# A change to a kernel

A Trainium2 kernel in Tile. Each change is traced through the code before it is run; then its result is given, and at the end why.

## The inputs

From the reference program:

~~~python
D_MODEL = 1024
BATCH = 1
SEQ = 2048
DEPTH = 1
MIX_WIDTH = D_MODEL
SB_WIDTH = D_MODEL // 2
SB_HEADS = 8
SB_HEAD_DIM = SB_WIDTH // SB_HEADS
POOL_WIDTH = MIX_WIDTH - SB_WIDTH
POOL_WINDOWS = (2, 4, 8, 16)
POOL_GROUPS = len(POOL_WINDOWS)
POOL_GROUP_DIM = POOL_WIDTH // POOL_GROUPS
IN_WIDTH = 3 * SB_WIDTH + POOL_WIDTH
D_FF = -(-8 * D_MODEL // (3 * 256)) * 256
Q_BLOCK = 128
N_MOD = 6
EPS = 1e-6
kernel_name = "hybrid_stickbreak_pool_block"
_drawn_inputs = setup_inputs
def setup_inputs(seed: int = 0) -> dict:
    key = jax.random.key(seed)
    ks = jax.random.split(key, 16)
    f32 = jnp.float32
    def nrm(k, shape, fan_in):
        return jax.random.normal(k, shape, f32) * fan_in ** -0.5
    def gain(k):
        return 1.0 + 0.05 * jax.random.normal(k, (DEPTH, D_MODEL), f32)
    return {
        "x": jax.random.normal(ks[0], (BATCH, SEQ, D_MODEL), f32),
        "c": jax.random.normal(ks[1], (BATCH, D_MODEL), f32),
        "w_cond": nrm(ks[2], (DEPTH, D_MODEL, N_MOD * D_MODEL), D_MODEL),
        "b_cond": 0.01 * jax.random.normal(ks[3], (DEPTH, N_MOD * D_MODEL), f32),
        "g_mix_pre": gain(ks[4]),
        "g_mix_post": gain(ks[5]),
        "w_in": nrm(ks[6], (DEPTH, D_MODEL, IN_WIDTH), D_MODEL),
        "w_pool": nrm(ks[7], (DEPTH, POOL_GROUPS, POOL_GROUP_DIM, POOL_GROUP_DIM), POOL_GROUP_DIM),
        "pool_scale": 1.0 + 0.1 * jax.random.normal(ks[8], (DEPTH, POOL_WIDTH), f32),
        "w_out": nrm(ks[9], (DEPTH, MIX_WIDTH, D_MODEL), MIX_WIDTH),
        "g_ffn_pre": gain(ks[10]),
        "g_ffn_post": gain(ks[11]),
        "w_gate": nrm(ks[12], (DEPTH, D_MODEL, D_FF), D_MODEL),
        "w_up": nrm(ks[13], (DEPTH, D_MODEL, D_FF), D_MODEL),
        "w_down": nrm(ks[14], (DEPTH, D_FF, D_MODEL), D_FF),
    }
def setup_inputs(seed=0):
    import zlib
    import numpy as np
    out = dict(_drawn_inputs(seed))
    spreads = {}
    factors = {'b_cond': 3.724}
    for name, (base, spread) in spreads.items():
        noise = np.random.default_rng([zlib.crc32(name.encode()), seed]).standard_normal(out[name].shape)
        drawn = base * np.exp(spread * noise) if base else spread * noise
        out[name] = __import__('jax').numpy.asarray(drawn.astype(out[name].dtype))
    for name, factor in factors.items():
        out[name] = (out[name] * factor).astype(out[name].dtype)
    return out
~~~

## The kernel

This version passes the check below. Parts that the changes do not touch are left out, as marked.

~~~python
from contextlib import ExitStack
import concourse.bass as bass
import concourse.tile as tile
from concourse import mybir
from concourse.masks import make_identity
from concourse._compat import with_exitstack
F32 = mybir.dt.float32
F32R = mybir.dt.float32r
AF = mybir.ActivationFunctionType
ALU = mybir.AluOpType
ET = mybir.EngineType
PSUM = bass.MemoryType.PSUM
DRAM = bass.MemoryType.DRAM
P = 128
S = 2048
D = 1024
KC = D // P
HEADS = 8
DH = 64
SBW = 512
NG = 4
DFF = 2816
NF = DFF // P
TB = 512
NTB = S // TB
NT = S // P
EPS = 1e-6
NEG = -1e30
YGAP = 3
LAG = 2
OFF = 7
ZB, WB = 3, 2
RB = 5
FT = {"sr": 4, "p1": 1, "u2": 2, "u3": 2, "u4": 1, "cu": 2, "s": 6, "gs": 3, "tr": 4, "gf": 1}
LA, HELD = 2, 4
@with_exitstack
def block_kernel(ctx, tc, x, c, w_cond, b_cond, g_mix_pre, g_mix_post, w_in, w_pool,
                 pool_scale, w_out, g_ffn_pre, g_ffn_post, w_gate, w_up, w_down, out):
    nc = tc.nc
    xf = x[0]
    of = out[0]
# ... lines 42 to 44 left out
    def raw(ap):
        return ap.bitcast(F32)
    def split(hi, lo, src, low=nc.vector):
        nc.scalar.copy(hi, src)
        low.tensor_tensor(lo, src, raw(hi), ALU.subtract)
    def rows(w):
        return w.rearrange("(kc p) n -> p kc n", p=P)
    def mm3(ps, terms, first=True, last=True):
        n = len(terms)
        for i, ((lh, ll), (rh, rl)) in enumerate(terms):
            nc.tensor.matmul(ps, lh, rh, start=first and i == 0, stop=False)
            nc.tensor.matmul(ps, lh, rl, start=False, stop=False)
            nc.tensor.matmul(ps, ll, rh, start=False, stop=last and i == n - 1)
    def open_pool(stack, name, bufs=1, side=None):
        kw = {"side": side} if side else {}
        return stack.enter_context(tc.tile_pool(name=name, bufs=bufs, reuse_waits="tile", **kw))
    dram = ctx.enter_context(tc.tile_pool(name="dram", bufs=1, space=DRAM))
    const = ctx.enter_context(tc.tile_pool(name="const", bufs=1))
    def dt(name, shape):
        return dram.tile(shape, F32, tag=name, name=name)
    qd = [[dt(f"qd{i}_{tb}", [2, P, TB]) for tb in range(NTB)] for i in range(4)]
    kd = [[dt(f"kd{i}_{tb}", [2, P, TB]) for tb in range(NTB)] for i in range(4)]
    vd = [dt(f"vd{i}", [TB, HEADS, P]) for i in range(NTB)]
    mtd = [dt(f"mtd{i}", [KC, P, TB]) for i in range(NTB)]
    x1d = [dt(f"x1d{i}", [P, D]) for i in range(NT)]
    h2d = [dt(f"h2d{i}", [P, KC, P]) for i in range(NT)]
    ga = [{n: dt(f"ga{sb}{n}", [P, NF // 2, TB]) for n in ("a11", "a12", "s1", "s2", "s3", "s4", "a22")} for sb in range(2)]
    f0d = [dt(f"f0d{i}", [P, TB]) for i in range(4)]
    td = {n: dt(f"td{n}", [P, NF // 2, TB]) for n in ("t1", "t2", "t3", "t4")}
    gmd = dt("gmd", [P, D])
    gfd = dt("gfd", [P, D])
    ident = const.tile([P, P], F32, tag="ident", name="ident")
    make_identity(nc, ident)
    mhalf = const.tile([P, 1], F32, tag="mhalf", name="mhalf")
    nc.vector.memset(mhalf, -0.5)
    mods = {n: const.tile([P, KC], F32, tag=n, name=n) for n in ("am", "bm", "af", "bf")}
    fx = None
    def ft(tag, name, shape=(P, TB)):
        return fx.tile(list(shape), F32, tag=tag, bufs=FT[tag], name=name)
    def rstd_of(pool, ss, name):
        v = pool.tile([P, 1], F32, tag="rs_v", bufs=2, name=f"{name}_v")
        nc.vector.tensor_scalar(v, ss, 1.0 / D, EPS, ALU.mult, ALU.add)
        r = pool.tile([P, 1], F32, tag="rs_r", bufs=2, name=f"{name}_r")
        nc.gpsimd.tensor_tensor(r, v, mhalf, ALU.pow)
        return r
    def modulated_t(pool, new_ps, xs, a, b, name):
        for half in range(2):
# ... lines 92 to 95 left out
            h32 = ft("tr", f"{name}_h{half}", (P, 4, P)) if pool is fx else pool.tile([P, 4, P], F32, tag="h32", bufs=4, name=f"{name}_h{half}")
# ... lines 97 to 107 left out
    order.enter_context(tc.manual_schedule(engines={ET.PE, ET.Activation, ET.DVE, ET.Pool}))
    psp = ph1.enter_context(tc.tile_pool(name="ps1", bufs=2, space=PSUM, reuse_waits="tile"))
# ... lines 110 to 112 left out
    def psum(tag, bufs, name):
        return psp.tile([P, TB], F32, tag=tag, bufs=bufs, name=name)
    turn = [0]
    def mm_ps(name, alone=False):
        turn[0] += 1
        return z_ps(name) if turn[0] % 2 and not alone else psum("mm", 1, name)
# ... lines 119 to 121 left out
    ident_r = c1.tile([P, P], F32R, tag="ident_r", name="ident_r")
    nc.vector.tensor_copy(ident_r, ident)
    ones = c1.tile([P, P], F32, tag="ones", name="ones")
    nc.vector.memset(ones, 1.0)
    neg32 = c1.tile([P, P], F32, tag="neg32", name="neg32")
# ... lines 127 to 129 left out
    neg_r = c1.tile([P, P], F32R, tag="neg_r", name="neg_r")
    nc.vector.tensor_copy(neg_r, neg32)
    rcnt = c1.tile([P, 16], F32, tag="rcnt", name="rcnt")
    for j in range(16):
        nc.gpsimd.memset(rcnt[:, j:j + 1], 1.0 / (j + 1))
    colv = c1.tile([P, 68], F32, tag="colv", name="colv")
    cs = c1.tile([P, KC], F32, tag="cs", name="cs")
    wp = [(c1.tile([P, P], F32R, tag=f"wph{g}", name=f"wph{g}"),
           c1.tile([P, P], F32R, tag=f"wpl{g}", name=f"wpl{g}")) for g in range(NG)]
    halo = [c1.tile([P, 16], F32, tag=f"halo{g}", name=f"halo{g}") for g in range(NG)]
    hts = ExitStack()
# ... lines 141 to 149 left out
    c_sb = cond.tile([P, KC], F32, tag="c", bufs=1, name="c_sb")
    nc.sync.dma_start(c_sb, c[0].rearrange("(p kc) -> p kc", p=P))
    vrows = cond.tile([P, P], F32, tag="vrows", bufs=1, name="vrows")
# ... lines 153 to 162 left out
    def cond_step(acc, part, kc):
        wc = cond.tile([P, D], F32, tag="wc", bufs=4, name=f"wc{part}_{kc}")
        nc.sync.dma_start(wc, wc_rows[:, kc, part * D:(part + 1) * D])
        if kc == 0:
            nc.vector.tensor_scalar_mul(acc, wc, cs[:, 0:1])
        elif part > 1 and kc % 2:
            nc.scalar.mul(wc, wc, cs[:, kc:kc + 1])
            nc.gpsimd.tensor_tensor(acc, acc, wc, ALU.add)
        else:
            nc.vector.scalar_tensor_tensor(acc, wc, cs[:, kc:kc + 1], acc, ALU.mult, ALU.add)
    def new_acc(part):
        return cond.tile([P, D], F32, tag="acc", bufs=2, name=f"acc{part}")
    def column_part(acc, part, dst):
        ps = t_ps(f"cp{part}")
        for kc in range(KC):
            nc.tensor.matmul(ps[:, kc:kc + 1], acc[:, kc * P:(kc + 1) * P], ones[:, 0:1],
                             start=True, stop=True)
        nc.vector.tensor_tensor(dst, ps[:, 0:KC], colv[:, part * KC:(part + 1) * KC], ALU.add)
    def scale_part(acc, part, dst, g0):
        column_part(acc, part, dst)
        nc.vector.scalar_tensor_tensor(dst, dst, 1.0, colv[:, g0:g0 + KC], ALU.add, ALU.mult)
    def gate_part(acc, part, g_post, dst):
        g = cond.tile([1, D], F32, tag="grow", bufs=1, name=f"gr{part}")
        nc.sync.dma_start(g, g_post)
        b = cond.tile([1, D], F32, tag="brow", bufs=1, name=f"br{part}")
        nc.sync.dma_start(b, b_cond[:, part * D:(part + 1) * D])
        o = cond.tile([P, D], F32, tag="wc", bufs=4, name=f"go{part}")
        for half in range(2):
# ... lines 191 to 213 left out
    def normed_rows(tb, j, xs=None):
        t0 = tb * TB + j * P
        xt = tokp.tile([P, D], F32, tag="xt", name=f"xt{tb}_{j}")
        nc.sync.dma_start(xt, xf[t0:t0 + P, :])
        if xs is None:
            xs = tokp.tile([P, D], F32, tag="xs", name=f"xs{tb}_{j}")
        ss = tokp.tile([P, 1], F32, tag="ss", name=f"ss{tb}_{j}")
        nc.scalar.activation(xs, xt, AF.Square, accum_out=ss)
        r = rstd_of(tokp, ss, f"x{tb}_{j}")
        nc.vector.tensor_scalar_mul(xs, xt, r)
        return xs
    def new_tokens(tb):
        pool = {0: ha, 1: hc, 2: hb, 3: ha}[tb]
        ht[tb] = (pool.tile([P, KC, TB], F32R, tag="hi", name=f"hth{tb}"),
                  pool.tile([P, KC, TB], F32R, tag="lo", name=f"htl{tb}"))
    def put_tokens(tb, j, xs):
        hi, lo = ht[tb]
        cols = slice(j * P, (j + 1) * P)
        for kcs, h32 in modulated_t(tokp, t_ps, xs, mods["am"], mods["bm"], f"x{tb}_{j}"):
            eng = nc.gpsimd if kcs.start == 0 else nc.vector
            def low(h=hi[:, kcs, cols], l=lo[:, kcs, cols], src=h32, eng=eng):
                nc.scalar.copy(h, src)
                eng.tensor_tensor(l, src, raw(h), ALU.subtract)
# ... lines 237 to 240 left out
        if j == 3:
            lows.pop(0)()
    def token_ops(tb, into=None):
        new_tokens(tb)
        xs = normed_rows(tb, 0, into and into[0])
        yield
        for j in range(4):
            nxt = normed_rows(tb, j + 1, into and into[j + 1]) if j < 3 else None
            yield from put_tokens(tb, j, xs)
            xs = nxt
    def store_qk(tb, ps, dst, name):
        eh = wst.tile([P, TB], F32R, tag="eh", bufs=1, name=f"{name}_{tb}h")
        el = wst.tile([P, TB], F32R, tag="el", bufs=1, name=f"{name}_{tb}l")
        split(eh, el, ps)
        nc.sync.dma_start(dst[tb][0], raw(eh))
        nc.sync.dma_start(dst[tb][1], raw(el))
    def pool_ops(tb, ps, g):
        win = 2 << g
        u = up.tile([P, 16 + TB], F32, tag="u", name=f"u{g}_{tb}")
        def take():
            nc.scalar.copy(u[:, 16:], ps)
            nc.gpsimd.tensor_copy(u[:, 0:16], halo[g])
            nc.gpsimd.tensor_copy(halo[g], u[:, TB:TB + 16])
        yield take
        prev, step, ahead, n = u, 1, 1, 0
        while step < win:
            cur = up.tile([P, 16 + TB], F32, tag=f"us{n % 2}", name=f"us{g}_{tb}_{step}")
# ... lines 268 to 270 left out
        m = up.tile([P, TB], F32, tag="um", name=f"um{g}_{tb}")
        def mean():
            nc.vector.scalar_tensor_tensor(m, prev[:, 16:], 1.0 / win, u[:, 16:], ALU.mult, ALU.subtract)
            if tb == 0:
                first = up.tile([P, 16], F32, tag="uf", name=f"uf{g}")
                nc.vector.tensor_tensor(first[:, 0:win], prev[:, 16:16 + win], rcnt[:, 0:win], ALU.mult)
                nc.vector.tensor_tensor(m[:, 0:win], first[:, 0:win], u[:, 16:16 + win], ALU.subtract)
        yield mean
        mh = up.tile([P, TB], F32R, tag="umh", name=f"umh{g}_{tb}")
        ml = up.tile([P, TB], F32R, tag="uml", name=f"uml{g}_{tb}")
        yield lambda: split(mh, ml, m)
        def finish():
            py = t_ps(f"y{g}_{tb}")
            mm3(py, [(wp[g], (mh, ml))])
            y = up.tile([P, TB], F32, tag="um", name=f"uy{g}_{tb}")
            nc.vector.tensor_scalar_mul(y, py, colv[:, 64 + g:65 + g])
            nc.sync.dma_start(mtd[tb][4 + g], y)
        yield finish
    small, urgent, delayed = [], [], []
# ... lines 290 to 307 left out
    def chunk_load(chunk, th):
        kind, m = chunk
        nm = f"w{kind}{m}_{th}"
        w32 = wst.tile([P, KC, P], F32, tag="w32", name=f"{nm}_32")
        n0 = base[kind] + m * P
        nc.sync.dma_start(w32, rows(w_in)[:, :, n0:n0 + P])
        return (w32, wst.tile([P, KC, P], F32R, tag="wh", name=f"{nm}_h"),
                wst.tile([P, KC, P], F32R, tag="wl", name=f"{nm}_l"))
    def chunk_split(c, part):
        ks = slice(2 * part, 2 * part + 2)
        split(c[1][:, ks, :], c[2][:, ks, :], c[0][:, ks, :], nc.gpsimd)
# ... lines 319 to 360 left out
    def store_v(tb, j, ps, pool):
        ve = pool.tile([P, HEADS, 2, DH], F32R, tag="ve", bufs=1, name=f"ve{tb}_{j}")
        split(ve[:, :, 0, :], ve[:, :, 1, :], ps.rearrange("p (h d) -> p h d", d=DH))
        nc.sync.dma_start(vd[tb][j * P:(j + 1) * P], raw(ve.rearrange("p h l d -> p h (l d)")))
    def drain_small():
        while small or urgent or delayed:
            run_small()
    def weave(main, sides):
        for n, _ in enumerate(main):
            for ops, first, every in sides:
                if n >= first and (n - first) % every == 0:
                    next(ops, None)
        for ops, _, _ in sides:
            for _ in ops:
                pass
    def rest_of_cond_ops():
        for op in rest_of_cond():
            op()
            yield
    chunks = [("u", g) for g in range(NG)] + [(kind, hp) for hp in range(4) for kind in "qk"]
    early = [hb.tile([P, 4, D], F32, tag=tag, name=f"early_{tag}") for tag in ("hi", "lo")]
# ... lines 382 to 397 left out
        for _ in put_tokens(0, j, ready[j]):
            pass
    for g in range(NG):
        w32 = cond.tile([P, P], F32, tag="wp32", name=f"wp32_{g}")
# ... lines 402 to 408 left out
    def v_weight_ops():
        condst.close()
        pool = open_pool(pro, "wv", bufs=2, side="right")
        wvs.extend((pool, pool.tile([P, KC, SBW], F32R, tag="wvh", bufs=1, name="wvh"),
                    pool.tile([P, KC, SBW], F32R, tag="wvl", bufs=1, name="wvl")))
        for j in range(4):
            cols = slice(j * P, (j + 1) * P)
            w32 = pool.tile([P, KC, P], F32, tag="wv32", bufs=1, name=f"wv32_{j}")
# ... lines 417 to 430 left out
    def block_loads(h, tb):
        hp, j = h // 2, h % 2
        r = slice(j * DH, (j + 1) * DH)
        kt = att.tile([P, TB], F32R, tag="kt", bufs=6, name=f"kt{h}_{tb}")
        vt = att.tile([P, 4, P], F32R, tag="vt", bufs=6, name=f"vt{h}_{tb}")
        kv[h, tb] = kt, vt
        qt = att.tile([P, 2, TB], F32R, tag="qt", name=f"qt{h}_{tb}")
# ... lines 438 to 445 left out
    def weights_step(u, i):
# ... lines 447 to 449 left out
        L = (i + 1) * P if diag else TB
# ... lines 451 to 457 left out
        sg = att.tile([P, TB], F32, tag="sg", bufs=5, name=f"sg{nm}")
# ... lines 459 to 461 left out
    def scan_step(u, i, z, sg, L, nm):
        diag = u[1] == u[2]
        pr = att.tile([P, TB + 1], F32, tag="pr", bufs=6, name=f"pr{nm}")
# ... lines 465 to 470 left out
        w = att.tile([P, TB], F32, tag="w", bufs=OFF + 4, name=f"w{nm}")
# ... lines 472 to 474 left out
    def turn_step(u, b):
        h, tb, sc = u
        i0 = b if sc == tb else 0
        lo0 = i0 * P
        nm = f"{h}_{tb}_{sc}_{b}"
        wt = t_ps(f"wt{nm}")
        for i in range(i0, 4):
            nc.tensor.transpose(wt[:, i * P:(i + 1) * P], wss[u][i][:, b * P:(b + 1) * P], ident)
        wh = att.tile([P, TB], F32R, tag="wth", bufs=4, name=f"wth{nm}")
        wl = att.tile([P, TB], F32R, tag="wtl", bufs=4, name=f"wtl{nm}")
        split(wh[:, lo0:], wl[:, lo0:], wt[:, lo0:])
        return wh, wl, lo0
    def values_step(u, b, wh, wl, lo0):
# ... lines 488 to 490 left out
        last = sc == 0 and b == 3
# ... lines 492 to 497 left out
        if last:
            o1 = att.tile([DH, TB], F32, tag="o1", bufs=1, name=f"o1_{h}_{tb}")
# ... lines 500 to 502 left out
    def unit_loads(u):
        h, tb, sc = u
        if sc == tb:
            qts[h, tb] = block_loads(h, tb)
# ... lines 507 to 510 left out
    def fillers():
        first = chunk_load(chunks[0], 1)
        for part in range(4):
            chunk_split(first, part)
        yield from pieces(1, chunks, tasks, [first])
        while small or urgent or delayed:
            run_small()
            yield
# ... lines 519 to 521 left out
    N_PIECES = 9 * 2 * len(chunks) + 10
# ... lines 523 to 525 left out
    HB_FREE = N_PIECES - 10 - 18 + 1
    END = 78
    START = 34
    for _ in range(START):
# ... lines 530 to 532 left out
    steps = [(u, i) for u in units for i in range(4)]
    wo32 = []
    def wo_load():
        k = len(wo32)
        if k < KC:
            w32 = wst.tile([P, D], F32, tag="w32", name=f"wo32_{k}")
            nc.sync.dma_start(w32, w_out[k * P:(k + 1) * P, :])
            wo32.append(w32)
    def wo_piece():
        nonlocal wo_next
        k, part = divmod(wo_next, 4)
        if part == 0:
            wo_load()
        cols = slice(part * 256, (part + 1) * 256)
        split(wo[k][0][:, cols], wo[k][1][:, cols], wo32[k][:, cols], (nc.gpsimd, nc.vector)[part % 2])
        wo_next += 1
    waiting = []
    spent = 0.0
    for n in range(len(steps) + OFF):
# ... lines 552 to 557 left out
        if len(scans) > 1 or n >= len(steps) and scans:
            scan_step(*scans.pop(0))
        if len(waiting) > LAG:
            values_step(*waiting.pop(0))
        if n >= OFF:
            u, b = steps[n - OFF]
            waiting.append((u, b, *turn_step(u, b)))
        goal = START + (N_PIECES - START) * spent / (4 * sum(area[:END]))
        while fill is not None and taken < goal:
# ... lines 567 to 569 left out
        for pool, here in ((hb, not wo and taken >= HB_FREE), (ha, len(wo) == 4 and fill is None)):
            if here:
                hi, lo = (pool.tile([P, 4, D], F32R, tag=tag, name=f"wo_{pool.name}{tag}")
# ... lines 573 to 584 left out
    psf = ctx.enter_context(tc.tile_pool(name="psf", bufs=8, space=PSUM, reuse_waits="tile"))
    f_ps = lambda name: psf.tile([P, TB], F32, tag="mm", name=name)
    ring = open_pool(ctx, "ring", bufs=RB)
    SBT = S // 2
    NTS = SBT // P
    HK = KC // 2
    HF = NF // 2
# ... lines 592 to 597 left out
    def operand(name):
        used[0] += 1
        pool = fx if fx is not None and used[0] % (RB + 1) == 0 else ring
        return [pool.tile([P, TB], F32R, tag=f"w{n}", bufs=1 if pool is fx else RB, name=f"{name}_{n}") for n in "hl"]
    def new_ops(pool, sb, names):
        return {n: (pool.tile([P, HK, TB], F32R, tag=f"{n}h", bufs=1, name=f"{n}h{sb}"),
                    pool.tile([P, HK, TB], F32R, tag=f"{n}l", bufs=1, name=f"{n}l{sb}")) for n in names}
    EARLY = ("b11", "b21", "t2", "t3")
    LATE = ("t1", "t4", "b22")
    def put(ops, n, cols, src, low=nc.vector):
        split(ops[n][0][:, :, cols], ops[n][1][:, :, cols], src, low)
    h2st = ExitStack()
    ops = new_ops(open_pool(h2st, "ops0"), 0, EARLY)
    op2st = ExitStack()
    op0 = open_pool(op2st, "op0")
    op = open_pool(op2st, "op2", bufs=2)
    gm = op.tile([P, D], F32, tag="gm", bufs=1, name="gm")
    nc.sync.dma_start(gm, gmd)
    def mix(T):
        tb, cols = T // 4, slice((T % 4) * P, (T % 4 + 1) * P)
        mh = op.tile([P, KC, P], F32R, tag="mh", name=f"mh_{T}")
        ml = op.tile([P, KC, P], F32R, tag="ml", name=f"ml_{T}")
        m32 = op0.tile([P, KC, P], F32, tag="m32", bufs=1, name=f"m32_{T}")
        nc.sync.dma_start(m32, mtd[tb][:, :, cols].rearrange("k p t -> p k t"))
        split(mh, ml, m32)
        xt = op.tile([P, D], F32, tag="xt", name=f"xr{T}")
        nc.sync.dma_start(xt, xf[T * P:(T + 1) * P, :])
        pss = []
        for nh in range(2):
            ps = f_ps(f"mix{T}_{nh}")
            cs2 = slice(nh * TB, (nh + 1) * TB)
            mm3(ps, [((mh[:, k, :], ml[:, k, :]), (wo[k][0][:, cs2], wo[k][1][:, cs2])) for k in range(KC)])
            pss.append(ps)
        return xt, pss
    def after_mix(T, xt, pss):
        ss = op.tile([P, 2], F32, tag="ss", name=f"mss{T}")
        x1 = op.tile([P, D], F32, tag="x1", name=f"x1_{T}")
        halves = [slice(nh * TB, (nh + 1) * TB) for nh in range(2)]
        for nh in range(2):
            nc.scalar.activation(x1[:, halves[nh]], pss[nh], AF.Square, accum_out=ss[:, nh:nh + 1])
        nc.vector.tensor_tensor(ss[:, 0:1], ss[:, 0:1], ss[:, 1:2], ALU.add)
        r = rstd_of(op, ss[:, 0:1], f"mr{T}")
        for nh in range(2):
            nc.vector.scalar_tensor_tensor(x1[:, halves[nh]], pss[nh], r, gm[:, halves[nh]], ALU.mult, ALU.mult)
            nc.gpsimd.tensor_tensor(x1[:, halves[nh]], x1[:, halves[nh]], xt[:, halves[nh]], ALU.add)
        nc.sync.dma_start(x1d[T], x1)
        s2 = op.tile([P, 1], F32, tag="s2", name=f"s2_{T}")
        nc.scalar.activation(xt, x1, AF.Square, accum_out=s2)
        r2 = rstd_of(op, s2, f"fr{T}")
        xs = ft("gf", f"x1s{T}", (P, D)) if fx else xt
        nc.vector.tensor_scalar_mul(xs, x1, r2)
        return xs
    held_rows = {}
    def put_h2(T, xs, pool=None):
        i, second = T % NTS % HK, T % NTS >= HK
        cols = slice(i * P, (i + 1) * P)
        for kcs, h32 in modulated_t(pool or op, f_ps, xs, mods["af"], mods["bf"], f"f{T}"):
            nc.sync.dma_start(h2d[T][:, kcs, :], h32)
            if T >= NTS:
                continue
            low_k = kcs.start == 0
            if not second:
                put(ops, "b11" if low_k else "b21", cols, h32)
                if low_k:
                    held_rows["b11"] = h32
            elif low_k:
                held_rows["b12"] = h32
            else:
                t3, t2 = held_rows["b12"], held_rows["b11"]
                nc.vector.tensor_tensor(t3, h32, t3, ALU.subtract)
                put(ops, "t3", cols, t3)
                nc.vector.tensor_tensor(t2, t3, t2, ALU.add)
                put(ops, "t2", cols, t2)
    late = []
    sequence = [sb * NTS + half * HK + i for sb in range(2) for i in range(HK) for half in range(2)]
    for T in sequence:
        m = mix(T)
        if T == sequence[-1]:
            hts.close()
            fx = open_pool(ctx, "fx", side="right")
        late.append((T, after_mix(T, *m)))
        if len(late) > 1:
            put_h2(*late.pop(0))
    steps = []
    class Step:
        def __init__(self, split, mm, take=()):
            self.split, self.mm, self.take, self.ahead = split, mm, list(take), []
    def quarters(w32):
        return [w32[:, i, k:k + HK, :].rearrange("p k n -> p (k n)") for i in (0, 1) for k in (0, HK)]
    def matrix(kind, src, sb, j, take):
        name = f"{kind}{sb}_{j}"
        st = {}
        def load():
            pool = ring if kind == "g" else fx
            st["w32"] = w32 = pool.tile([P, 2, KC, P], F32, tag="w32", bufs=1, name=f"{name}_32")
            for i, f in enumerate((j, j + HF)):
                nc.sync.dma_start(w32[:, i], rows(src)[:, :, f * P:(f + 1) * P])
            st["a11"], st["a12"], st["s1"], st["a22"] = quarters(w32)
        def s3():
            st["s3"] = ft("sr", f"{name}_s3")
            nc.gpsimd.tensor_tensor(st["s3"], st["a11"], st["s1"], ALU.subtract)
        def s1():
            nc.gpsimd.tensor_tensor(st["s1"], st["s1"], st["a22"], ALU.add)
        def s2():
            st["s2"] = ft("sr", f"{name}_s2")
            nc.gpsimd.tensor_tensor(st["s2"], st["s1"], st["a11"], ALU.subtract)
        def s4():
            st["s4"] = ft("sr", f"{name}_s4")
            nc.gpsimd.tensor_tensor(st["s4"], st["a12"], st["s2"], ALU.subtract)
        def plus(tag, ps, rest):
            t = ft(tag, f"{tag}{name}")
            nc.vector.tensor_tensor(t, ps, rest, ALU.add)
            return t
        def take_p1(ps):
            st["p1"] = ft("p1", f"p1{name}")
            nc.scalar.copy(st["p1"], ps)
        def take_p6(ps):
            st["u2"] = plus("u2", ps, st["p1"])
        def take_p7(ps):
            st["u3"] = plus("u3", ps, st["u2"])
        def take_p5(ps):
            take(1, 1, ps, st["u3"])
            st["u4"] = plus("u4", ps, st["u2"])
        def step(w, t, after):
            def split_w():
                h, l = operand(f"{name}_{w}")
                split(h, l, st[w])
                st[w + "r"] = [x.rearrange("p (k n) -> p k n", k=HK) for x in (h, l)]
            def mm():
                st["ps"] = ps = f_ps(f"{t}_{name}")
                (wh, wl), (th, tl) = st[w + "r"], ops[t]
                mm3(ps, [((wh[:, k, :], wl[:, k, :]), (th[:, k, :], tl[:, k, :])) for k in range(HK)])
                return ps
            s = Step(split_w, mm)
            s.take = [lambda: after(s.ps)]
            return s
        r = [step("a11", "b11", take_p1),
             step("a12", "b21", lambda ps: take(0, 0, ps, st["p1"])),
             step("s2", "t2", take_p6),
             step("s3", "t3", take_p7),
             step("s1", "t1", take_p5),
             step("a22", "t4", lambda ps: take(1, 0, ps, st["u3"])),
             step("s4", "b22", lambda ps: take(0, 1, ps, st["u4"]))]
        r[0].ahead = [(5, load), (3, s3), (3, s1), (2, s2), (0, s4)]
        return r
    def gate_up(sb, j):
        ss = {}
        def take_gate(i, tb, ps, rest):
            s = ss[i, tb] = ft("s", f"s{sb}_{j}_{i}{tb}")
            nc.vector.tensor_tensor(s, ps, rest, ALU.add)
            nc.scalar.activation(s, s, AF.Silu)
        def keep(n, s):
            nc.sync.dma_start(ga[sb][n][:, j, :], s)
        def take_up(i, tb, ps, rest):
            s = ss[i, tb]
            u = ft("cu", f"cu{sb}_{j}_{i}{tb}")
            nc.vector.tensor_tensor(u, ps, rest, ALU.add)
            nc.gpsimd.tensor_tensor(s, s, u, ALU.mult)
            if (i, tb) != (0, 1):
                keep({(0, 0): "a11", (1, 1): "a22", (1, 0): "a12"}[i, tb], s)
                return
            a11, a12, a22 = ss[0, 0], ss[1, 0], ss[1, 1]
            s3, s2, s4 = (ft("gs", f"g{n}{sb}_{j}") for n in ("s3", "s2", "s4"))
            nc.gpsimd.tensor_tensor(s3, a11, s, ALU.subtract)
            keep("s3", s3)
            nc.gpsimd.tensor_tensor(s, s, a22, ALU.add)
            keep("s1", s)
            nc.gpsimd.tensor_tensor(s2, s, a11, ALU.subtract)
            keep("s2", s2)
            nc.gpsimd.tensor_tensor(s4, a12, s2, ALU.subtract)
            keep("s4", s4)
        g, u = matrix("g", w_gate, sb, j, take_gate), matrix("u", w_up, sb, j, take_up)
        r = g[:4] + u[:4] + g[4:] + u[4:] if sb == j == 0 else g + u
        if sb == 0 and j > 0:
            for i, at in [(j - 1, 10 if j < HF - 1 else 2)] + [(j, 10)] * (j == HF - 1):
                for n, op in zip((8, 5, 4, 2, 0), down_sums(i)):
                    r[at].ahead.append((n, op))
        return r
    def combine(eng, b11, b12, b21, b22):
        for n, t, x, y, op in (("t3", b12, b22, b12, ALU.subtract), ("t2", b11, b12, b11, ALU.add),
                               ("t1", b22, b22, b11, ALU.subtract), ("t4", b21, b21, b11, ALU.subtract)):
            eng.tensor_tensor(t, x, y, op)
            yield n, t
    def down_sums(j):
        st = []
        def load():
            for i, n0 in ((j, 0), (j, TB), (j + HF, 0), (j + HF, TB)):
                st.append(ft("tr", f"wd{i}_{n0}"))
                nc.sync.dma_start(st[-1], w_down[i * P:(i + 1) * P, n0:n0 + TB])
            st.append(combine(nc.gpsimd, *st))
        def one():
            n, t = next(st[4])
            nc.sync.dma_start(td[n][:, j, :], t)
        return [load] + [one] * 4
    def raw_tokens(tags, sb, i):
        r = []
        for n, tag in enumerate(tags):
            t = ft(tag, f"hs{sb}_{i}_{n}", (P, HK, P))
            half, k = n % 2, n // 2 * HK
            nc.sync.dma_start(t, h2d[sb * NTS + half * HK + i][:, k:k + HK, :])
            r.append(t)
        return r
    def late_operands():
        sets = [["tr"] * 4, ["gs"] * 3 + ["u4"]]
        raw = [raw_tokens(sets[i], 0, i) for i in range(2)]
        for i in range(HK):
# ... lines 804 to 810 left out
            yield
            put(ops, "t4", cols, b21)
            put(ops, "b22", cols, b22)
            if i < 2:
                raw.append(raw_tokens(sets[i], 0, i + 2))
            yield
        put_h2(*late.pop(0), fx)
        yield
    def token_operands():
        raw = raw_tokens(["sr"] * 4, 1, 0)
        yield
        for i in range(HK):
            cols = slice(i * P, (i + 1) * P)
            b11, b12, b21, b22 = raw
            for n, t in (("b11", b11), ("b21", b21), ("b22", b22)):
                put(ops, n, cols, t)
                yield
            done = []
            for n, t in combine(nc.gpsimd, *raw):
                done.append((n, t))
                yield
                put(ops, *((n, cols, t)))
            if i + 1 < HK:
                raw = raw_tokens(["sr"] * 4, 1, i + 1)
                yield
    def down(sb, dn):
        st = {}
        slots = ["u2", "u2", "u3", "u3", "cu", "cu"] + ["s"] * 6
        wd_rows = w_down.rearrange("(i j p) n -> i p j n", p=P, i=2)
        quads = []
        def start():
            st["gf"] = gf = ft("gf", f"gf{sb}", (P, D))
            nc.sync.dma_start(gf, gfd)
            st["ss"] = dn().tile([P, NTS, 2], F32, tag="fss", bufs=1, name=f"fss{sb}")
            for n in ("v", "c22", "u"):
                st[n] = [ft(slots.pop(0), f"y{sb}_{n}{i}") for i in range(HK)]
        def add_block(ps, i, j, g, w):
            cols = slice(i * P, (i + 1) * P)
            mm3(ps, [((g[0][:, cols], g[1][:, cols]), w)], first=j == 0, last=j == HF - 1)
        def phase(n, a, b, take, held=0, end=None, row0=0):
            if b[0] == "b":
                src = wd_rows[b[1] == "2"][:, :, (b[2] == "2") * TB:][:, :, 0:TB]
            else:
                src = td[b]
            ph = {}
            QF = 3 if n == "p1" else 4
            def chunk(j):
                name = f"{sb}{n}_{j}"
                def load_g():
                    m = min(QF, HF - j)
                    t = (ring, fx)[len(quads) % 2].tile([P, 4, TB], F32, tag="w32", bufs=1, name=f"g{name}")
                    quads.append(t)
                    ph["gq", j // QF] = t
                    nc.sync.dma_start(t[:, 0:m], ga[sb][a][:, j:j + m, :])
                def load_w():
                    ph["w", j] = t = ft("tr", f"w{name}")
                    nc.sync.dma_start(t, src[:, j, :])
                def split_gw():
                    pairs = []
                    for kind, s in (("g", ph["gq", j // QF][:, j % QF, :]), ("w", ph["w", j])):
                        if j >= HF - held:
                            pair = [dn().tile([P, TB], F32R, tag=f"{kind}k{l}", bufs=held, name=f"{kind}{name}{l}") for l in "hl"]
                        else:
                            pair = operand(f"{kind}{name}")
                        split(*pair, s)
                        pairs.append(pair)
                    ph[j] = pairs
                def mm():
                    if j == 0:
                        ph["ps"] = [f_ps(f"dn{sb}{n}_{i}") for i in range(HK)]
                    for i in range(HK):
                        add_block(ph["ps"][i], i, j, *ph[j])
                s = Step(split_gw, mm)
                if j % QF == 0:
                    s.ahead.append((5, load_g))
                s.ahead.append((4, load_w))
                if j == HF - 1:
                    s.take = [lambda i=i: take(i, ph["ps"][i]) for i in range(HK)]
                    if end is not None:
                        x, y, z = s.take, *([lambda i=i, f=f: f(i) for i in range(HK)] for f in (lambda i: norm(row0 + i), end))
                        s.take = [x[0], x[1], y[0], x[2], y[1], z[0], x[3], y[2], z[1], y[3], z[2], z[3]]
                if held and j >= HF - held:
                    s.mm = lambda: None
                    s.take = []
                return s
            r = [chunk(j) for j in range(HF)]
            if held:
                def tail(i):
                    def mm():
                        for j in range(HF - held, HF):
                            add_block(ph["ps"][i], i, j, *ph[j])
                    last = [lambda: end(i - 1)] if i else []
                    if i == HK - 1:
                        last.append(lambda: end(i))
                    return Step(lambda: None, mm, [lambda: take(i, ph["ps"][i]), lambda: norm(i)] + last)
                r += [tail(i) for i in range(HK)]
            return r
        def add(t, ps, rest):
            nc.vector.tensor_tensor(t, ps, rest, ALU.add)
        def half_done(t, row, half, junk, eng=nc.gpsimd):
            nc.scalar.activation(junk, t, AF.Square, accum_out=st["ss"][:, row, half:half + 1])
            eng.tensor_tensor(t, t, st["gf"][:, half * TB:(half + 1) * TB], ALU.mult)
        def row_tile(tag, kind, row):
            if not sb:
                return ft(tag, f"{kind}{sb}_{row}{tag}")
            return dn().tile([P, TB], F32, tag=f"{kind}{tag}", bufs=HK, name=f"{kind}{sb}_{row}{tag}")
        def fetch(row):
            st["x1", row] = [row_tile(tag, "x1b", row) for tag in ("p1", "u4")]
            for half, t in enumerate(st["x1", row]):
                nc.sync.dma_start(t, x1d[sb * NTS + row][:, half * TB:(half + 1) * TB])
            if not sb and row < HK:
                st["c11", row] = c = ft("gs", f"c{row}")
                nc.sync.dma_start(c, f0d[row])
        def norm(row):
            r = st["ss"][:, row, 0:1]
            nc.vector.tensor_tensor(r, r, st["ss"][:, row, 1:2], ALU.add)
            nc.vector.tensor_scalar(r, r, 1.0 / D, EPS, ALU.mult, ALU.add)
            nc.gpsimd.tensor_tensor(r, r, mhalf, ALU.pow)
        def finish(row, c):
            r = st["ss"][:, row, 0:1]
            T = sb * NTS + row
            x1 = st["x1", row]
            for half in (1, 0):
                nc.vector.scalar_tensor_tensor(c[half], c[half], r, x1[half], ALU.mult, ALU.add)
                nc.sync.dma_start(of[T * P:(T + 1) * P, half * TB:(half + 1) * TB], c[half])
        def take_p1(i, ps):
            nc.scalar.copy(st["u"][i], ps)
        def take_p2(i, ps):
            c = st["c11", i] = row_tile("gs", "c", i)
            add(c, ps, st["u"][i])
            half_done(c, i, 0, ps)
            if not sb:
                nc.sync.dma_start(f0d[i], c)
        def take_p6(i, ps):
            add(st["u"][i], ps, st["u"][i])
        def take_p7(i, ps):
            add(st["v"][i], ps, st["u"][i])
        def take_p5(i, ps):
            add(st["c22"][i], ps, st["v"][i])
            add(st["u"][i], ps, st["u"][i])
            half_done(st["c22"][i], HK + i, 1, ps)
            if sb or i == 0:
                fetch(HK + i)
        def take_p4(i, ps):
            v = st["v"][i]
            add(v, ps, v)
            half_done(v, HK + i, 0, ps)
        def end_p4(i):
            finish(HK + i, (st["v"][i], st["c22"][i]))
            if not sb:
                fetch((HK + i + 1) % NTS)
            elif i == HK - 1:
                for row in range(HK):
                    fetch(row)
        def take_p3(i, ps):
            u = st["u"][i]
            add(u, ps, u)
            half_done(u, i, 1, ps, nc.vector if sb else nc.gpsimd)
        def end_p3(i):
            finish(i, (st["c11", i], st["u"][i]))
            if not sb and i + 1 < HK:
                fetch(i + 1)
        r = []
        for n, a, b, take in (("p1", "a11", "b11", take_p1), ("p2", "a12", "b21", take_p2), ("p6", "s2", "t2", take_p6),
                              ("p7", "s3", "t3", take_p7), ("p5", "s1", "t1", take_p5), ("p4", "a22", "t4", take_p4),
                              ("p3", "s4", "b22", take_p3)):
            held = HELD if sb and n == "p3" else 0
            r += phase(n, a, b, take, held, *{"p4": (end_p4, HK), "p3": (end_p3, 0)}.get(n, ()))
        r[0].ahead.append((0, start))
        return r
    op2st.close()
    order2 = ExitStack()
    order2.enter_context(tc.manual_schedule(engines={ET.PE, ET.Activation, ET.DVE, ET.Pool}))
    dnst = ExitStack()
    pools = {}
    def halves():
        def switch():
            nonlocal ops, h2st
            h2st.close()
            h2st = ExitStack()
            ops = new_ops(open_pool(h2st, "ops1"), 1, EARLY + LATE)
        def last():
            h2st.close()
            pools[1] = open_pool(dnst, "dn1")
        small = open_pool(ctx, "dn0", side="right")
        pools[0] = small
        r = []
        for sb in range(2):
            for j in range(HF):
                r += gate_up(sb, j)
            d = down(sb, lambda sb=sb: pools[sb])
            d[0].ahead.insert(0, (0, last if sb else switch))
            if sb == 0:
                ops1_at = len(r) + 1
            r += d
        return r, ops1_at
    steps, ops1_at = halves()
    sides = {0: late_operands, ops1_at: token_operands}
    ops.update(new_ops(open_pool(h2st, "ops0b"), 0, LATE))
    ahead = {}
    for n, s in enumerate(steps):
        for k, op in s.ahead:
            ahead.setdefault(max(n - k, -1), []).append(op)
    takes, side = [], None
    for op in ahead.pop(-1, []):
        op()
    for n in range(LA):
        steps[n].split()
    for n, s in enumerate(steps):
        for op in ahead.get(n, []):
            op()
        s.ps = s.mm()
        for _ in range(1 + len(takes) // 4):
            if takes:
                takes.pop(0)()
        if n + LA < len(steps):
            steps[n + LA].split()
        if n in sides:
            side = sides[n]()
        if side is not None and next(side, 0) == 0:
            side = None
        takes += s.take
    for t in takes:
        t()
    order2.close()
    dnst.close()
_INS = ["x", "c", "w_cond", "b_cond", "g_mix_pre", "g_mix_post", "w_in", "w_pool", "pool_scale",
        "w_out", "g_ffn_pre", "g_ffn_post", "w_gate", "w_up", "w_down"]
_OUT = ((1, S, D), "float32")
def kernel(**inputs):
# ... lines 1041 to 1045 left out
    for name in _INS:
        a = _np.ascontiguousarray(inputs[name])
        arrays[f"in_{name}_dram"] = a
        args.append(nc.dram_tensor(f"in_{name}_dram", a.shape, mybir.dt.from_np(a.dtype), kind="ExternalInput").ap())
    o = nc.dram_tensor("out_0_dram", _OUT[0], F32, kind="ExternalOutput").ap()
# ... lines 1051 to 1055 left out
~~~

## The check

Each version is built for the chip and then run in the instruction-level simulator with its race detector on. The run must end, and the outputs must be finite and agree with the reference within bounds. A version can fail by a data race, a semaphore race, a deadlock, NaN or inf, wrong values, a read of memory that it has not written, or a refusal by the build. The simulator fills memory that was never written with NaN and refuses most reads of bytes that still belong to an earlier tile. Tile gives a tile its slot at its first write; tiles of one tag take their slots in the order in which the code first writes them, while other ready work may be reordered; a deadlock over slots is found when the kernel is built. The race detector takes semaphore waits and drains, with what follows from them, as order. Queue order serves between TensorE's matmuls and transposes, except in the row-tile case below; on another engine it does not order a compute instruction's write after an earlier compute instruction's read, whatever the distance. It also counts as data races, when nothing orders them, two engines on one PSUM bank and 32-partition quadrant, reads included; two matmuls from different row tiles of one tiling mode into one bank and quadrant; and two Pool instructions in which different Q7 cores both read or both write the same 16 partitions, the cores being counted from each operand's start partition. A wait on an engine's compute instruction covers its earlier compute instructions. Most reads of SBUF or PSUM bytes last written under another tensor's name are refused, padding included.

## Change 1, to the kernel above

~~~diff
--- before.py
+++ after.py
@@ -30,9 +30,9 @@
 LAG = 2
 OFF = 7
 ZB, WB = 3, 2
-RB = 5
 FT = {"sr": 4, "p1": 1, "u2": 2, "u3": 2, "u4": 1, "cu": 2, "s": 6, "gs": 3, "tr": 4, "gf": 1}
-LA, HELD = 2, 4
+PAIRS, HELD = 6, 4
+RB = PAIRS - 1
 @with_exitstack
 def block_kernel(ctx, tc, x, c, w_cond, b_cond, g_mix_pre, g_mix_post, w_in, w_pool,
                  pool_scale, w_out, g_ffn_pre, g_ffn_post, w_gate, w_up, w_down, out):
@@ -69,7 +69,7 @@
     x1d = [dt(f"x1d{i}", [P, D]) for i in range(NT)]
     h2d = [dt(f"h2d{i}", [P, KC, P]) for i in range(NT)]
     ga = [{n: dt(f"ga{sb}{n}", [P, NF // 2, TB]) for n in ("a11", "a12", "s1", "s2", "s3", "s4", "a22")} for sb in range(2)]
-    f0d = [dt(f"f0d{i}", [P, TB]) for i in range(4)]
+    f0d = [dt(f"f0d{i}", [P, TB]) for i in range(NT // 2)]
     td = {n: dt(f"td{n}", [P, NF // 2, TB]) for n in ("t1", "t2", "t3", "t4")}
     gmd = dt("gmd", [P, D])
     gfd = dt("gfd", [P, D])
@@ -668,20 +668,10 @@
                 put(ops, "t3", cols, t3)
                 nc.vector.tensor_tensor(t2, t3, t2, ALU.add)
                 put(ops, "t2", cols, t2)
-    late = []
-    sequence = [sb * NTS + half * HK + i for sb in range(2) for i in range(HK) for half in range(2)]
-    for T in sequence:
-        m = mix(T)
-        if T == sequence[-1]:
-            hts.close()
-            fx = open_pool(ctx, "fx", side="right")
-        late.append((T, after_mix(T, *m)))
-        if len(late) > 1:
-            put_h2(*late.pop(0))
     steps = []
     class Step:
-        def __init__(self, split, mm, take=()):
-            self.split, self.mm, self.take, self.ahead = split, mm, list(take), []
+        def __init__(self, pairs, split, mm, take=()):
+            self.pairs, self.split, self.mm, self.take, self.ahead = pairs, split, mm, list(take), []
     def quarters(w32):
         return [w32[:, i, k:k + HK, :].rearrange("p k n -> p (k n)") for i in (0, 1) for k in (0, HK)]
     def matrix(kind, src, sb, j, take):
@@ -709,7 +699,7 @@
             nc.vector.tensor_tensor(t, ps, rest, ALU.add)
             return t
         def take_p1(ps):
-            st["p1"] = ft("p1", f"p1{name}")
+            st["p1"] = ft("u4" if sb == j == 0 and kind == "u" else "p1", f"p1{name}")
             nc.scalar.copy(st["p1"], ps)
         def take_p6(ps):
             st["u2"] = plus("u2", ps, st["p1"])
@@ -728,7 +718,7 @@
                 (wh, wl), (th, tl) = st[w + "r"], ops[t]
                 mm3(ps, [((wh[:, k, :], wl[:, k, :]), (th[:, k, :], tl[:, k, :])) for k in range(HK)])
                 return ps
-            s = Step(split_w, mm)
+            s = Step(1, split_w, mm)
             s.take = [lambda: after(s.ps)]
             return s
         r = [step("a11", "b11", take_p1),
@@ -738,7 +728,7 @@
              step("s1", "t1", take_p5),
              step("a22", "t4", lambda ps: take(1, 0, ps, st["u3"])),
              step("s4", "b22", lambda ps: take(0, 1, ps, st["u4"]))]
-        r[0].ahead = [(5, load), (3, s3), (3, s1), (2, s2), (0, s4)]
+        r[0].ahead = [(8, load), (5, s3), (5, s1), (4, s2), (1, s4)]
         return r
     def gate_up(sb, j):
         ss = {}
@@ -767,9 +757,9 @@
             nc.gpsimd.tensor_tensor(s4, a12, s2, ALU.subtract)
             keep("s4", s4)
         g, u = matrix("g", w_gate, sb, j, take_gate), matrix("u", w_up, sb, j, take_up)
-        r = g[:4] + u[:4] + g[4:] + u[4:] if sb == j == 0 else g + u
+        r = g[:2] + u[:2] + g[2:4] + u[2:4] + g[4:] + u[4:] if sb == j == 0 else g + u
         if sb == 0 and j > 0:
-            for i, at in [(j - 1, 10 if j < HF - 1 else 2)] + [(j, 10)] * (j == HF - 1):
+            for i, at in [(j - 1, {HF - 2: 7, HF - 1: 1}.get(j, 10))] + [(j, 9)] * (j == HF - 1):
                 for n, op in zip((8, 5, 4, 2, 0), down_sums(i)):
                     r[at].ahead.append((n, op))
         return r
@@ -823,26 +813,24 @@
             cols = slice(i * P, (i + 1) * P)
             b11, b12, b21, b22 = raw
             for n, t in (("b11", b11), ("b21", b21), ("b22", b22)):
-                put(ops, n, cols, t)
+                put(ops, n, cols, t, nc.gpsimd)
                 yield
-            done = []
             for n, t in combine(nc.gpsimd, *raw):
-                done.append((n, t))
                 yield
-                put(ops, *((n, cols, t)))
+                put(ops, n, cols, t, nc.gpsimd)
             if i + 1 < HK:
                 raw = raw_tokens(["sr"] * 4, 1, i + 1)
                 yield
     def down(sb, dn):
         st = {}
-        slots = ["u2", "u2", "u3", "u3", "cu", "cu"] + ["s"] * 6
+        slots = ["s"] * 4 + ["u2", "u2", "u3", "u3"]
         wd_rows = w_down.rearrange("(i j p) n -> i p j n", p=P, i=2)
         quads = []
         def start():
             st["gf"] = gf = ft("gf", f"gf{sb}", (P, D))
             nc.sync.dma_start(gf, gfd)
             st["ss"] = dn().tile([P, NTS, 2], F32, tag="fss", bufs=1, name=f"fss{sb}")
-            for n in ("v", "c22", "u"):
+            for n in ("v", "u"):
                 st[n] = [ft(slots.pop(0), f"y{sb}_{n}{i}") for i in range(HK)]
         def add_block(ps, i, j, g, w):
             cols = slice(i * P, (i + 1) * P)
@@ -880,10 +868,10 @@
                         ph["ps"] = [f_ps(f"dn{sb}{n}_{i}") for i in range(HK)]
                     for i in range(HK):
                         add_block(ph["ps"][i], i, j, *ph[j])
-                s = Step(split_gw, mm)
+                s = Step(2, split_gw, mm)
                 if j % QF == 0:
                     s.ahead.append((5, load_g))
-                s.ahead.append((4, load_w))
+                s.ahead.append((5, load_w))
                 if j == HF - 1:
                     s.take = [lambda i=i: take(i, ph["ps"][i]) for i in range(HK)]
                     if end is not None:
@@ -899,10 +887,10 @@
                     def mm():
                         for j in range(HF - held, HF):
                             add_block(ph["ps"][i], i, j, *ph[j])
-                    last = [lambda: end(i - 1)] if i else []
+                    last = ([lambda: end(i - 1)] if i else []) + [lambda: norm(i)]
                     if i == HK - 1:
                         last.append(lambda: end(i))
-                    return Step(lambda: None, mm, [lambda: take(i, ph["ps"][i]), lambda: norm(i)] + last)
+                    return Step(0, lambda: None, mm, [lambda: take(i, ph["ps"][i])] + last)
                 r += [tail(i) for i in range(HK)]
             return r
         def add(t, ps, rest):
@@ -913,13 +901,19 @@
         def row_tile(tag, kind, row):
             if not sb:
                 return ft(tag, f"{kind}{sb}_{row}{tag}")
-            return dn().tile([P, TB], F32, tag=f"{kind}{tag}", bufs=HK, name=f"{kind}{sb}_{row}{tag}")
+            return dn().tile([P, TB], F32, tag=f"{kind}{tag}", bufs=NTS, name=f"{kind}{sb}_{row}{tag}")
+        def first_half(row, ps, rest):
+            c = st["c", row] = row_tile("gs", "c", row)
+            add(c, ps, rest)
+            half_done(c, row, int(row >= HK), ps)
+            if not sb:
+                nc.sync.dma_start(f0d[row], c)
         def fetch(row):
-            st["x1", row] = [row_tile(tag, "x1b", row) for tag in ("p1", "u4")]
+            st["x1", row] = [row_tile(tag, "x1b", row) for tag in ("cu", "s")]
             for half, t in enumerate(st["x1", row]):
                 nc.sync.dma_start(t, x1d[sb * NTS + row][:, half * TB:(half + 1) * TB])
-            if not sb and row < HK:
-                st["c11", row] = c = ft("gs", f"c{row}")
+            if not sb:
+                st["c", row] = c = ft("gs", f"cr{row}")
                 nc.sync.dma_start(c, f0d[row])
         def norm(row):
             r = st["ss"][:, row, 0:1]
@@ -935,41 +929,38 @@
                 nc.sync.dma_start(of[T * P:(T + 1) * P, half * TB:(half + 1) * TB], c[half])
         def take_p1(i, ps):
             nc.scalar.copy(st["u"][i], ps)
+            if sb:
+                fetch(HK + i)
         def take_p2(i, ps):
-            c = st["c11", i] = row_tile("gs", "c", i)
-            add(c, ps, st["u"][i])
-            half_done(c, i, 0, ps)
-            if not sb:
-                nc.sync.dma_start(f0d[i], c)
+            first_half(i, ps, st["u"][i])
+            if sb:
+                fetch(i)
         def take_p6(i, ps):
             add(st["u"][i], ps, st["u"][i])
         def take_p7(i, ps):
             add(st["v"][i], ps, st["u"][i])
         def take_p5(i, ps):
-            add(st["c22"][i], ps, st["v"][i])
+            first_half(HK + i, ps, st["v"][i])
             add(st["u"][i], ps, st["u"][i])
-            half_done(st["c22"][i], HK + i, 1, ps)
-            if sb or i == 0:
-                fetch(HK + i)
+            if not sb and i == HK - 1:
+                fetch(HK)
+                fetch(HK + 1)
         def take_p4(i, ps):
             v = st["v"][i]
             add(v, ps, v)
             half_done(v, HK + i, 0, ps)
         def end_p4(i):
-            finish(HK + i, (st["v"][i], st["c22"][i]))
+            finish(HK + i, (st["v"][i], st["c", HK + i]))
             if not sb:
-                fetch((HK + i + 1) % NTS)
-            elif i == HK - 1:
-                for row in range(HK):
-                    fetch(row)
+                fetch((HK + i + 2) % NTS)
         def take_p3(i, ps):
             u = st["u"][i]
             add(u, ps, u)
-            half_done(u, i, 1, ps, nc.vector if sb else nc.gpsimd)
+            half_done(u, i, 1, ps, nc.vector if sb and i == HK - 1 else nc.gpsimd)
         def end_p3(i):
-            finish(i, (st["c11", i], st["u"][i]))
-            if not sb and i + 1 < HK:
-                fetch(i + 1)
+            finish(i, (st["c", i], st["u"][i]))
+            if not sb and i + 2 < HK:
+                fetch(i + 2)
         r = []
         for n, a, b, take in (("p1", "a11", "b11", take_p1), ("p2", "a12", "b21", take_p2), ("p6", "s2", "t2", take_p6),
                               ("p7", "s3", "t3", take_p7), ("p5", "s1", "t1", take_p5), ("p4", "a22", "t4", take_p4),
@@ -978,9 +969,6 @@
             r += phase(n, a, b, take, held, *{"p4": (end_p4, HK), "p3": (end_p3, 0)}.get(n, ()))
         r[0].ahead.append((0, start))
         return r
-    op2st.close()
-    order2 = ExitStack()
-    order2.enter_context(tc.manual_schedule(engines={ET.PE, ET.Activation, ET.DVE, ET.Pool}))
     dnst = ExitStack()
     pools = {}
     def halves():
@@ -992,8 +980,6 @@
         def last():
             h2st.close()
             pools[1] = open_pool(dnst, "dn1")
-        small = open_pool(ctx, "dn0", side="right")
-        pools[0] = small
         r = []
         for sb in range(2):
             for j in range(HF):
@@ -1005,26 +991,48 @@
             r += d
         return r, ops1_at
     steps, ops1_at = halves()
+    ahead = {}
+    for n, s in enumerate(steps):
+        for k, do in s.ahead:
+            ahead.setdefault(max(n - k, -1), []).append(do)
+    split_to = 0
+    def split_up_to(n):
+        nonlocal split_to
+        while split_to < len(steps) and sum(s.pairs for s in steps[n:split_to + 1]) <= PAIRS:
+            steps[split_to].split()
+            split_to += 1
+    late = []
+    sequence = [sb * NTS + half * HK + i for sb in range(2) for i in range(HK) for half in range(2)]
+    for T in sequence:
+        if T == sequence[-1]:
+            ahead[-1].pop(0)()
+            while split_to < 2:
+                steps[split_to].split()
+                split_to += 1
+        m = mix(T)
+        if T == sequence[-1]:
+            hts.close()
+            fx = open_pool(ctx, "fx", side="right")
+        late.append((T, after_mix(T, *m)))
+        if len(late) > 1:
+            put_h2(*late.pop(0))
+    op2st.close()
+    order2 = ExitStack()
+    order2.enter_context(tc.manual_schedule(engines={ET.PE, ET.Activation, ET.DVE, ET.Pool}))
+    pools[0] = open_pool(ctx, "dn0", side="right")
     sides = {0: late_operands, ops1_at: token_operands}
     ops.update(new_ops(open_pool(h2st, "ops0b"), 0, LATE))
-    ahead = {}
+    takes, side = [], None
+    for do in ahead.pop(-1):
+        do()
     for n, s in enumerate(steps):
-        for k, op in s.ahead:
-            ahead.setdefault(max(n - k, -1), []).append(op)
-    takes, side = [], None
-    for op in ahead.pop(-1, []):
-        op()
-    for n in range(LA):
-        steps[n].split()
-    for n, s in enumerate(steps):
-        for op in ahead.get(n, []):
-            op()
+        for do in ahead.get(n, []):
+            do()
         s.ps = s.mm()
+        split_up_to(n)
         for _ in range(1 + len(takes) // 4):
             if takes:
                 takes.pop(0)()
-        if n + LA < len(steps):
-            steps[n + LA].split()
         if n in sides:
             side = sides[n]()
         if side is not None and next(side, 0) == 0:
~~~

### Trace

1. Diff, in order.
   - Constants: `LA` goes; `PAIRS = 6`, `RB = 5` as before. `f0d` grows from 4 to 8 DRAM tiles.
   - The mix loop moves below the definition of `steps`. The first `ahead` entry and two splits run before the last `mix`.
   - `Step` gains `pairs`.
   - `take_p1`: the first up matrix (`sb == j == 0`) takes its `p1` from tag `"u4"`.
   - `matrix` leads become 8, 5, 5, 4, 1; the first unit is reordered to `g[:2] + u[:2] + g[2:4] + u[2:4]`; `down_sums` positions move.
   - `token_operands`: low halves go to Pool.
   - `down`: slots become four `"s"`, two `"u2"`, two `"u3"`; `c22` goes; `first_half` and `fetch` use `"gs"`, `"cu"`, `"s"`; `row_tile` has `bufs=NTS`.
   - Main loop: `split_up_to(n)` follows the matmul and precedes the takes. `dn0` opens later.

2. Early splits. `ahead[-1]` is filled in step order, so step 0 comes first and its first entry is `load` with k = 8. `pop(0)` is the load of g, from `ring`, legal while `fx` is None. Splits 0 and 1 read `a11` and `a12`, quarters of that load, untouched by `s1`, which writes the third quarter. `operand` gives `used` 1 and 2, both from `ring`. The names exist before use.

3. Operand slots. At n = 0, `sum(s.pairs for s in steps[0:split_to + 1]) <= 6` admits steps 2 to 5. Uses 3, 4, 5 fall in `ring`, use 6 in `fx`: six pairs for six slots. At n = 1 step 6 takes `ring` slot 1, whose readers are step 0's matmuls, already issued on the in-order PE. Slot order matches step order, so no cycle comes from here.

4. Tag `"sr"` has four slots. Before the loop Pool writes g's s3, s2, s4, then u's s3 and s2. The fifth needs a freed tile: g's s3 and s2 are read by the splits of steps 4 and 5 on ACT and DVE at n = 0. Do those splits wait for later Pool work? They read g's s2 and s3, which Pool produces before u's s2, and u's quarters, which come by DMA. Pool waits but is released.

5. Why `"u4"`: with the new order g's `p1` lives from step 0 until `take_p6` of step 4, and u's `p1` is written at step 2, so one `"p1"` slot no longer serves. Who else uses `"u4"`, with `FT["u4"] = 1`? `late_operands` has `sets = [["tr"] * 4, ["gs"] * 3 + ["u4"]]` and `raw = [raw_tokens(sets[i], 0, i) for i in range(2)]`. Its fourth tile has half = 1, k = HK, which is the b22 block. Does u's `p1` come while that tile is still needed?

6. Take timing. n = 0: no takes, then step 0's is queued. n = 1: `1 + 1 // 4` = 1 pop, step 0's. n = 2: step 1's; step 2's is queued. n = 3: u's `take_p1`, an ACT `nc.scalar.copy(st["p1"], ps)` into `"u4"`. Step 2 is `u[0]`, since r starts `g[:2] + u[:2]`.

7. Side timing. `sides = {0: late_operands, ...}` starts the generator at n = 0, after the takes. Call 1 (n = 0) loads raw[0] and raw[1], so raw[1]'s b22 tile is the first `"u4"` tile. Each i has two printed yields: one before `put(ops, "t4", cols, b21)` and one after the `raw.append`. Lines 804 to 810 are left out; any yield there only delays things. Call 2 (n = 1) puts i = 0; call 3 (n = 2) reaches i = 1's first yield; call 4 (n = 3, after the takes) does `put(ops, "b22", cols, b22)` for i = 1 at the earliest. In the earlier code the first other `"u4"` use was g's `take_p5` at step 8, popped at n = 9, after i = 3's put at call 8 (n = 7), so two yields per i fits that code.

8. Can that order be satisfied? `put` calls `split`, whose first instruction is `nc.scalar.copy(hi, src)` on ACT, reading the raw b22 tile. So ACT carries, in written order, first the copy into u's `p1` and then the copy that reads raw[1]'s b22. `order2` has `manual_schedule` over PE, Activation, DVE and Pool, so the two are not exchanged, and the Trainium skill's PSUM page states that ScalarE's queue is strict FIFO. The first copy needs the only `"u4"` slot; the slot is freed once all readers of raw[1]'s b22 are done; one of those is behind it on the same engine. This is a cycle.

9. Could the tile be swapped before it is needed? The b22 operand must come from that block: `raw_tokens` puts it last and `put(ops, "b22", cols, b22)` is printed. `h2d` is read nowhere else for it in this generator. Could u's `p1` get the slot first? The raw load is written at n = 0, three iterations earlier, and tiles of a tag are first written in code order. The cycle stands.

10. Remaining places. `dn1` has three row tags of eight 2 KiB tiles (48 KiB), held pairs 4 × 4 × 2 = 32 KiB and a small `fss`; it replaces `ops1` with 14 tiles of 8 KiB = 112 KiB, so it fits.

11. `down`, sb = 0. Slots: v takes four `"s"`, u takes two `"u2"` and two `"u3"`. `fetch(HK)` and `fetch(HK + 1)` take two `"cu"` and the last two `"s"`, plus two of three `"gs"`. Each later fetch follows a `finish` two rows earlier. `f0d[row]` is written in `first_half` for all eight rows before its fetch. This closes.

12. `token_operands` with `nc.gpsimd`: `put` gives Pool SBUF operands only (`src`, hi and lo), so no PSUM reaches it. `half_done`'s `junk` is PSUM written by ACT, which is legal.

13. Weighing: the only fault found is the `"u4"` cycle at n = 3. It depends on fixed program order and a single slot, so it holds on every schedule, and it should be found while slots are assigned at build time. The forecast is a deadlock.

Verdict before the run: it deadlocks (chance of passing: 6 in 100).

### Result

The version deadlocked.

~~~text
DeadlockException: Deadlock detected!
Tile g0_1_32_13005 (needed by I-13006, InstDMACopy from kernel.py::684) is waiting for a slot of tag 'w32' of pool 'ring' (bufs=1); all of that tag's slots are held by g0_0_32_12668.
Tile u0_1_32_13188 (needed by I-13189, InstDMACopy from kernel.py::684) is waiting for a slot of tag 'w32' of pool 'fx' (bufs=1); all of that tag's slots are held by u0_0_32_12809.
Tile gf0_16524 (needed by I-16525, InstDMACopy from kernel.py::831) is waiting for a slot of tag 'gf' of pool 'fx' (bufs=1); all of that tag's slots are held by x1s15_12762.
Tile p1u0_0_12942 (needed by I-12943, InstTensorCopy from kernel.py::703) is waiting for a slot of tag 'u4' of pool 'fx' (bufs=1); all of that tag's slots are held by hs0_1_3_12860.
Tile hs0_3_2_12952 (needed by I-12953, InstDMACopy from kernel.py::787) is waiting for a slot of tag 'gs' of pool 'fx' (bufs=3); all of that tag's slots are held by hs0_1_2_12858, hs0_3_0_12948, hs0_3_1_12950.
If the tiles on a line above must be live at the same time, raise bufs= for their tag or give some of them another tag.
  line 1059, in kernel: with tile.TileContext(nc) as tc:
~~~

## Trying a fix

Steps 5 to 8 found it: p1u0_0_12942 waits for the "u4" slot of hs0_1_3_12860; the other lines follow. Tag "cu" has room. Separately, take_p5 now calls first_half, whose half_done squares into ps, before u reads ps; the adds must come first.

~~~diff
--- before.py
+++ after.py
@@ -700,5 +700,5 @@
             return t
         def take_p1(ps):
-            st["p1"] = ft("u4" if sb == j == 0 and kind == "u" else "p1", f"p1{name}")
+            st["p1"] = ft("cu" if sb == j == 0 and kind == "u" else "p1", f"p1{name}")
             nc.scalar.copy(st["p1"], ps)
         def take_p6(ps):
@@ -941,6 +941,6 @@
             add(st["v"][i], ps, st["u"][i])
         def take_p5(i, ps):
+            add(st["u"][i], ps, st["u"][i])
             first_half(HK + i, ps, st["v"][i])
-            add(st["u"][i], ps, st["u"][i])
             if not sb and i == HK - 1:
                 fetch(HK)
~~~

"cu" has two slots: u's p1 holds one from step 2 to take_p6 of step 6, the product at step 3 uses the other, and the next "cu" tile comes at step 11. "u4" returns to its earlier users. The swapped additions are independent, and ps is now overwritten last. No space is added. The risk is a third fault in the down phase's reshuffled tags or in left-out lines; the counts recounted there close. Chance of passing: 85 in 100.

The patched version passed the check.

The run confirms both edits together: the build finds an order and the values agree with the reference; the patched version was not run on a chip. Neither edit was run alone, so the swap in `take_p5` rests on the code. The patch cures the fault for the check and gives up nothing that the change set out to do. The other takes that call `half_done` or `first_half` need no mending: each reads `ps` before the squares land there.

## Why change 1 failed

A tile of a full tag cannot be written until all readers of a tile that holds one of its slots have run. With one slot, none of the holder's readers may stand behind the new tile's writer on one engine, nor wait for work that does. `FT` gives the slot count, and `manual_schedule` fixes the order. Before the change, `g[:4] + u[:4]` put g's `take_p6` at step 2, ahead of u's `p1` at step 4, so one `"p1"` slot served both.

The second rule is that a PSUM tile passed as `junk` is dead afterwards. The earlier `take_p5` called `half_done` after both adds; `first_half` pulled it ahead of u's.

On a chip. The build stops while the instructions are being ordered, so no program exists and nothing reaches a chip.

The trace in hindsight. The forecast was right. Step 8 decided it, on the take timing of step 6 and the call timing of step 7.

Step 7 rests partly on the left-out lines of `late_operands`; the message settles that doubt, because `hs0_1_3` is still live when `p1u0_0` asks.

Step 12 stops at "which is legal" and misses the fault in `take_p5`. Its wrong values would have reached rows 0 to 3 of each half through `take_p3`; no run showed them, since the build stopped first and the patched version no longer has them.

To carry over. When a reorder moves a tile to a one-slot tag that a side generator also uses, list both users in each engine's issue order and check that no reader of the holder stands behind the new writer or waits for work that does.
